# A two-layer transformer trunk with mixed attention and a squared-ReLU MLP

A Trainium2 kernel in raw Bass, and a series of changes to it. Each change is traced through the code, then its result is given.

The sync engine streams weight pieces into the four-slot ring `w_raw`; the scalar engine copies each piece to `w_hi` and raises `hi_done`, the vector engine stores the remainder in `w_lo` and raises `lo_done`, and the tensor engine multiplies both parts and raises `piece_used`. Transposes go one at a time through `bank_T`, with `t_full` raised when one is written and `t_free` when it has been taken out. Each of the two layers runs `FRONT` projection pieces, with attention slots and transposes placed at given pieces by `STEPS_PE` and `STEPS_SIDE`, then the `N2T` transposes, then four supers of 64 MLP pieces. All order between engines comes from counted semaphores, and the vector engine orders many of its own dependent steps through `dve_own`, counted by `region`, `link` and `close`.

## The inputs

The reference program's inputs, by name, type and shape:

~~~text
x: float32 [1, 256, 2048]
c: float32 [1, 2048]
positions: int32 [1, 256]
ada_w: float32 [2, 2048, 12288]
ada_b: float32 [2, 12288]
norm_mix: float32 [2, 2048]
norm_mlp: float32 [2, 2048]
w_in: float32 [2, 2048, 4956]
fox_b_f: float32 [2, 4]
mla_q_norm: float32 [2, 512]
mla_w_uq: float32 [2, 512, 768]
mla_kv_norm: float32 [2, 256]
mla_w_ukv: float32 [2, 256, 1024]
nsa_pos_k: float32 [2, 32, 128]
nsa_pos_v: float32 [2, 32, 128]
nsa_cmp_k_w1: float32 [2, 4096, 512]
nsa_cmp_k_w2: float32 [2, 512, 128]
nsa_cmp_v_w1: float32 [2, 4096, 512]
nsa_cmp_v_w2: float32 [2, 512, 128]
out_norm: float32 [2, 2048]
w_out: float32 [2, 2048, 2048]
mlp_w1: float32 [2, 2048, 8192]
mlp_w2: float32 [2, 8192, 2048]
final_norm: float32 [2048]
~~~

## The kernel

This version passes the check below. Parts that the changes do not touch are left out, as marked.

~~~python
import numpy as np
from contextlib import ExitStack
import concourse.bass as bass
from concourse import mybir
F32 = mybir.dt.float32
F32R = mybir.dt.float32r
I32 = mybir.dt.int32
ALU = mybir.AluOpType
ACT = mybir.ActivationFunctionType
AX = mybir.AxisListType
P = 128
D = 2048
SEQ = 256
LAYERS = 2
KT = D // P
FF = 4 * D
IN_COLS = 4956
EPS = 1e-6
NEG = -1e30
MLA_SCALE = (128 + 64) ** -0.5
HEAD_SCALE = 128 ** -0.5
THETA = 500000.0
TWO_PI = 2 * np.pi
CHUNKS = [
# ... lines 25 to 47 left out
OUT_ROWS = [4, 6, 0, 2, 8, 10, 12, 14]
def block_of(name, w, p, per):
    if w == "w_out":
        return OUT_ROWS[p + (4 if name in ("wo0b", "wo1b") else 0)]
    return p * per
CI = {c[0]: i for i, c in enumerate(CHUNKS)}
NPIECES = [c[4] // c[5] for c in CHUNKS]
FIRST = [sum(NPIECES[:i]) for i in range(len(CHUNKS))]
FRONT = sum(NPIECES)
SUPERS = 4
MLP_CHUNKS = 8
SUPER = MLP_CHUNKS * 8
PIECES = FRONT + SUPERS * SUPER
RING = 4
PCHUNKS = (len(CHUNKS) + SUPERS * MLP_CHUNKS) // 2
assert FRONT % RING == 0 and SUPER % RING == 0 and len(CHUNKS) % 2 == 0
ADA_N = 1024
ADA_FRONT = 8 * KT
ADA_LAYER = ADA_FRONT + SUPERS * KT
assert ADA_FRONT <= FRONT
ADA_FIRST = SUPERS * KT
FIRST_RING = 8
UNITS = [("slc", h) for h in range(8)] + [("win", h) for h in range(8)] + \
        [("fox", h) for h in range(4)] + [("mla", h) for h in range(4)]
NU = len(UNITS)
SLOTS = list(range(16)) + [None, None] + list(range(16, NU)) + [None, None]
LAST_NSA, LAST_FOX, LAST_MLA = 15, 19, 23
def piece(name, p):
    return FIRST[CI[name]] + p
STEPS_PE = {}
T_LAG = {}
STEPS_SIDE = {}
def pe_at(q, step):
    STEPS_PE.setdefault(q, []).append(step)
def side_at(q, step):
    STEPS_SIDE.setdefault(q, []).append(step)
def t_step(q, name, lag=2):
    pe_at(q, ("T", name))
    T_LAG[name] = lag
# ... lines 87 to 90 left out
for q, name in ((piece("nqb", 2), "nqa0"), (piece("nqb", 4), "nqa1"), (piece("nqb", 6), "cum"),
                (piece("kc", 2), "nqb0"), (piece("kc", 4), "nqb1"), (piece("vc", 2), "nq7"), (piece("vc", 4), "kcT"),
                (piece("vs", 2), "vcT"), (piece("vs", 4), "ks"), (piece("vw", 2), "kw"),
                (piece("ckv", 3), "cq0"), (piece("ckv", 5), "cq1"), (piece("fq", 3), "ckv0"), (piece("fq", 5), "kr"),
                (piece("fk", 0), "fq0"), (piece("fk", 2), "fq1"), (piece("fk", 4), "uq0n"), (piece("fk", 6), "uq0r"),
                (piece("fv", 0), "fk0"), (piece("fv", 2), "fk1"), (piece("fv", 4), "uq1n"), (piece("fv", 6), "uq1r"),
                (piece("cw1", 0), "k0"), (piece("cw1", 2), "k1"),
                (piece("cw1", 20), "ofox0"), (piece("cw1", 22), "ofox1"), (piece("cw1", 24), "hid0"),
                (piece("cw1", 26), "kcmp"), (piece("cw1", 28), "csc"), (piece("cw1", 30), "cpt")):
    t_step(q, name)
side_at(piece("cw1", 18), ("rms", "ofox"))
side_at(piece("cw1", 17), ("hpre", 0))
for s, q in enumerate([piece("vw", 2) + (14 * k) // 5 for k in range(18)]
                      + [piece("cw1", 0) + 3 * k for k in range(10)]):
    pe_at(q, ("slot", s))
    side_at(q + 3, ("slot", s))
assert len(SLOTS) == 28
W = piece("wo0a", 0)
side_at(W, ("rms", "omla"))
t_step(W, "omla0", lag=1)
t_step(W, "omla1", lag=1)
side_at(W + 1, ("hpre", 1))
for q, name in ((W + 2, "hid1"), (W + 3, "vcmp"), (W + 4, "vrep"), (W + 4, "co0"), (W + 4, "co1"), (W + 5, "co2"),
                (W + 5, "co3")):
    t_step(q, name, lag=1)
side_at(W + 6, ("rms", "onsa"))
for name in ("onsa0", "onsa1", "onsa2", "onsa3"):
    t_step(W + 7, name, lag=1)
# ... lines 119 to 123 left out
ADA_AT = []
# ... lines 125 to 131 left out
ADA_NO = {q: n for n, q in enumerate(ADA_AT)}
ADA_BLOCKS = [0, 1, 6, 7, 2, 3, 4, 5]
for b in range(8):
    t_step(ADA_AT[KT * b + KT - 1], f"ada{b}")
GATE_ROWS = [f"gta{j}" for j in range(4)] + [f"gtm{j}" for j in range(4)]
CHUNK_OF = [i for i in range(len(CHUNKS)) for p in range(NPIECES[i])]
N1_PIECES = {f"n1_{k}": [k + 2] for k in range(2, 8)}
N1_PIECES["n1_0"], N1_PIECES["n1_1"] = [], list(range(4))
KINDS = ["evac", "hpre", "T", "slot", "rms", "diag"]
# ... lines 141 to 150 left out
T_NAMES = N1T + [s[1] for q in range(FRONT) for s in STEPS_PE.get(q, []) if s[0] == "T"] + N2T
T_NO = {n: i for i, n in enumerate(T_NAMES)}
T_FRONT = len(T_NAMES)
T_SUPER = 9
T_LAYER = T_FRONT + SUPERS * T_SUPER
T_PROLOGUE = 4 + 4
PACKS = 4
Y_NAMES = [f"n1y{j}" for j in range(4)] + ["nqa", "nqb", "kc", "vc", "vs", "cq", "ckv", "fq", "uq0",
                                           "fk", "uq1", "kv0", "kv1"] + [f"n2y{j}" for j in range(4)]
Y_NO = {n: i for i, n in enumerate(Y_NAMES)}
Y_FRONT = len(Y_NAMES)
Y_LAYER = Y_FRONT + SUPERS * 4
Y_LAST_T = {"nqa": "nqa1", "fq": "fq1", "fk": "fk1", "cq": "cq1", "ckv": "kr", "nqb": "nqb1", "uq0": "uq0r",
# ... lines 164 to 167 left out
Y_LAST_SPLIT = {"cq": "cq1", "ckv": "ckv0"}
# ... lines 169 to 171 left out
SPLIT_NAMES = [n for n in T_NAMES if n[:2] in ("n1", "n2") or n in
               ("cq0", "cq1", "ckv0", "kcT", "vcT", "ofox0", "ofox1", "omla0", "omla1",
                "onsa0", "onsa1", "onsa2", "onsa3")]
SPLIT_NO = {n: i for i, n in enumerate(SPLIT_NAMES)}
SPLIT_FRONT = len(SPLIT_NAMES)
SPLIT_LAYER = SPLIT_FRONT + SUPERS * 8
RMS_NAMES = ["n1", "cq", "ckv", "ofox", "omla", "onsa", "n2"]
RMS_NO = {n: i for i, n in enumerate(RMS_NAMES)}
RMS_LAYER = len(RMS_NAMES)
GAINS = 54
G_MIX, G_MLP, G_OUT, G_Q, G_KV = 0, 16, 32, 48, 52
DVE_PROLOGUE, DVE_FRONT, DVE_SUPER = 30, 260, 20
def trunk(nc, x, c, positions, inv_freq, ada_w, ada_b, norm_mix, norm_mlp, w_in, fox_b_f, mla_q_norm, mla_w_uq,
          mla_kv_norm, mla_w_ukv, nsa_pos_k, nsa_pos_v, cmp_k_w1, cmp_k_w2, cmp_v_w1, cmp_v_w2,
          out_norm, w_out, mlp_w1, mlp_w2, final_norm, out):
    with ExitStack() as ctx:
        def sb(name, shape, dt=F32):
            return ctx.enter_context(nc.sbuf_tensor(name, shape, dt))
        def sem(name):
            return ctx.enter_context(nc.semaphore(name))
        X = sb("X", [P, 2, D])
# ... lines 193 to 231 left out
        cmx, csum = small[:, 112:128], small[:, 128:144]
        def area(at, n):
            return arena[:, at:at + n]
        FQ = area(0, 1024).rearrange("p (h t) -> p h t", h=4)
        FK = area(1024, 1024).rearrange("p (h t) -> p h t", h=4)
        FV = area(2048, 1024).rearrange("p (m n) -> p m n", m=2)
        KS = area(4864, 512).rearrange("p (g t) -> p g t", g=2)
        KW = area(5376, 512).rearrange("p (g t) -> p g t", g=2)
        VS = area(5888, 512).rearrange("p (m n) -> p m n", m=2)
        VW = area(6400, 512).rearrange("p (m n) -> p m n", m=2)
        MQ = area(3072, 1024).rearrange("p (h t) -> p h t", h=4)
        MQR = area(4096, 512).rearrange("p (a t) -> p a t", a=2)
        MKR = area(4608, 256)
        MK = area(4864, 1024).rearrange("p (h t) -> p h t", h=4)
        MV = area(5888, 1024).rearrange("p (m n) -> p m n", m=2)
        NQ = area(6912, 2048).rearrange("p (h t) -> p h t", h=8)
        ONSA = area(8960, 2048).rearrange("p (h m n) -> p h m n", h=8, m=2)
# ... lines 249 to 260 left out
        VBD = area(4864, 1024).rearrange("p (h n) -> p h n", h=8)
        GTA = area(6912, 2048)
        GTM = area(1024, 2048)
        FNB = area(6912, 2048)
        O_FOX = area(0, 1024).rearrange("p (h m n) -> p h m n", h=4, m=2)
        O_MLA = area(3072, 1024).rearrange("p (h m n) -> p h m n", h=4, m=2)
        uflat_hi = uT_hi[:, :, :].rearrange("p k t -> p (k t)")
        uflat_lo = uT_lo[:, :, :].rearrange("p k t -> p (k t)")
        BLK = [uflat_hi[:, 1536:1536 + 33 * 64], uflat_lo[:, 1536:1536 + 33 * 64]]
# ... lines 270 to 272 left out
        acc = [ctx.enter_context(nc.psum_tensor(f"acc{i}", [P, 2, 512], F32)) for i in range(2)]
        bank_S = ctx.enter_context(nc.psum_tensor("bank_S", [P, 4, P], F32))
        bank_PT = ctx.enter_context(nc.psum_tensor("bank_PT", [P, 4, P], F32))
        bank_O = ctx.enter_context(nc.psum_tensor("bank_O", [P, 2, SEQ], F32))
        bank_T = ctx.enter_context(nc.psum_tensor("bank_T", [P, 2, SEQ], F32))
# ... lines 278 to 317 left out
        def layer_t(l, n):
            return l * T_LAYER + T_PROLOGUE + n + 1
        def used(l, q):
            return l * PIECES + q + 1 + RING
        def chunk_done(l, name):
            return used(l, FIRST[CI[name]] + NPIECES[CI[name]] - 1)
        def y_slot(n):
            return ybuf[:, n % 2]
        def v_half(n, t):
            return ybuf[:, n % 2, :, 256 * t:256 * t + 256]
        block = ctx.enter_context(nc.Block())
        @block.sync
        def _(sp):
            def ada_tile(at, first_row, col, n):
                row, col = sp.snap(first_row), sp.snap(col)
                sp.wait_ge(ada_used, at + n + FIRST_RING - 1)
                sp.dma_start(ada_raw[:, n % 2, :], ada_dram[bass.ds(row, P), bass.ds(col, ADA_N)]
                             ).then_inc(ada_landed[n % 2], 16)
            with sp.Fori(0, SUPERS) as b:
                for kt in range(KT):
                    col = sp.snap(b * ADA_N)
                    sp.wait_ge(ada_used, b * KT + kt + 1)
                    sp.dma_start(first_raw[:, kt % FIRST_RING, :], ada_dram[kt * P:kt * P + P, bass.ds(col, ADA_N)]
                                 ).then_inc(first_landed[kt % FIRST_RING], 16)
            def put(at, q, weights, row, nk, col, n):
                if type(col) is int:
                    width = weights.shape[1]
# ... lines 345 to 347 left out
                else:
                    row, col = sp.snap(row), sp.snap(col)
                    src = weights[bass.ds(row, nk * P), bass.ds(col, n)]
                sp.wait_ge(lo_done, at + q + 1)
                sp.dma_start(w_raw[:, q % RING, 0:nk, 0:n], src.rearrange("(k p) n -> p k n", p=P)
                             ).then_inc(raw_landed[q % RING], 16)
            with sp.Fori(0, LAYERS) as l:
                for i, (name, w, c0, n, kts, per) in enumerate(CHUNKS):
                    for p in range(NPIECES[i]):
# ... lines 357 to 368 left out
                        if q == piece("cw1", 24):
                            sp.wait_ge(s_oev, l * NU + LAST_FOX + 1)
                            for j in range(2):
                                sp.dma_start(cw2[j], cw2_dram[j][bass.ds(l * 512, 512), :]
                                             .rearrange("(k p) n -> p k n", p=P)).then_inc(cw2_landed, 16)
                with sp.Fori(0, SUPERS) as s:
                    for ch in range(MLP_CHUNKS):
                        for p in range(8):
# ... lines 377 to 382 left out
                            if q % 4 == 1:
                                ada_tile(l * ADA_LAYER + SUPERS * KT + ADA_FRONT + s * KT,
                                         l * -D + D + (q // 4) * P, s * ADA_N, q // 4)
            sp.wait_ge(sumsq, 2 * LAYERS * RMS_LAYER)
            sp.dma_start(FNB, final_norm.rearrange("(a n) -> a n", a=1).broadcast_to([P, D])).then_inc(fn_landed, 16)
            sp.wait_ge(out_ready, 1)
            sp.dma_start(out_dram, X[:, :, :]).then_inc(stored, 16)
            sp.wait_ge(stored, 16)
        @block.gpsimd
        def _(pool):
            n = 0
            gp = nc.gpsimd
            def link(ins):
                nonlocal n
                n += 1
                ins.then_inc(pool_own, 1)
                pool.wait_ge(pool_own, n)
            def select(out_, fill, base, pattern, mult, op=ALU.is_ge):
                link(gp.affine_select(out=out_, in_=out_, compare_op=op, fill=fill, base=base, pattern=pattern,
                                      channel_multiplier=mult))
            link(gp.memset(ident[:], 0.0))
            select(ident[:], 1.0, 0, [[-1, P]], 1, ALU.not_equal)
            link(gp.memset(nident[:], 0.0))
            select(nident[:], -1.0, 0, [[-1, 4]], 1, ALU.not_equal)
            link(gp.memset(ones[:], 1.0))
            link(gp.memset(mhalf, -0.5))
            link(gp.memset(tri[:], 1.0))
            select(tri[:], 0.0, 0, [[1, P]], -1)
            link(gp.memset(causal[:], 0.0))
            select(causal[:], NEG, 0, [[-1, P]], 1)
            link(gp.memset(cmask[:], 0.0))
            select(cmask[:], NEG, -31, [[P, 2], [-16, 16]], 1)
            link(gp.memset(cmask[:, :, 15:16], NEG))
            link(gp.memset(any_ok[:], 1.0))
            select(any_ok[:], 0.0, -31, [[P, 2]], 1)
            link(gp.memset(bmask[:], 1.0))
            select(bmask[:], 0.0, 0, [[-16, 8]], 1)
            select(bmask[:], 0.0, 15, [[16, 8]], -1)
            link(gp.memset(Rsel[:], 0.0))
            r4 = Rsel[:].rearrange("r (g h n) -> r g h n", g=2, h=4)
            select(r4, 1.0, 0, [[-16, 2], [0, 4], [-1, 16]], 1, ALU.not_equal)
            link(gp.memset(I2[:], 0.0))
            select(I2[:], 1.0, 0, [[-1, 32]], 1, ALU.not_equal)
            select(I2[:], 1.0, -32, [[-1, 32]], 1, ALU.not_equal)
            link(gp.memset(uT_hi[:, 6:16, :].bitcast(F32), 0.0))
            gp.memset(uT_lo[:, 6:16, :].bitcast(F32), 0.0).then_inc(consts, 1)
            with pool.Fori(0, RMS_LAYER * LAYERS + 1) as r:
                pool.wait_ge(meansq, r + 1)
                gp.tensor_tensor(rstd, ms, mhalf, ALU.pow).then_inc(rstd_done, 1)
        @block.scalar
        def _(act):
            a = nc.scalar
            rows = diag[:, :, 0:P]
            for l in range(LAYERS):
                o = l * GAINS
                for v, at, n in ((norm_mix, G_MIX, 16), (norm_mlp, G_MLP, 16), (out_norm, G_OUT, 16),
                                 (mla_q_norm, G_Q, 4), (mla_kv_norm, G_KV, 2)):
                    act.dma_start(rows[o + at:o + at + n, 0, :], v[l].rearrange("(k p) -> k p", p=P)).then_inc(packed, 16)
                act.dma_start(rows[0:96, 1 + l, :], ada_b[l].rearrange("(k p) -> k p", p=P)).then_inc(packed, 16)
                act.dma_start(rows[64 * l:64 * l + 32, 3, :], nsa_pos_k[l]).then_inc(packed, 16)
                act.dma_start(rows[64 * l + 32:64 * l + 64, 3, :], nsa_pos_v[l]).then_inc(packed, 16)
            o = LAYERS * GAINS
            act.dma_start(rows[o:o + KT, 0, :], c[0].rearrange("(k p) -> k p", p=P)).then_inc(packed, 16)
            act.dma_start(rope_b[:, 0:2].bitcast(I32), positions.rearrange("a (m p) -> p (a m)", p=P),
                         allow_slow_non_contiguous=True
                         ).then_inc(loaded, 16)
            act.dma_start(rope_b[:, 32:64], inv_freq.broadcast_to([P, 32])).then_inc(loaded, 16)
            act.dma_start(fbias[:, :, :].rearrange("p l h -> p (l h)"),
                         fox_b_f.rearrange("(a l) h -> a (l h)", a=1).broadcast_to([P, LAYERS * 4])).then_inc(loaded, 16)
            act.dma_start(X[:, :, :], x_dram).then_inc(x_landed, 16)
            act.wait_ge(t_free, 1)
            a.activation(silu_c[:], gcols[:, LAYERS * GAINS:], ACT.Exp, scale=-1.0).then_inc(silu_e, 1)
            act.wait_ge(ang_ready, 1)
            a.activation(cos[:], cos[:], ACT.Sin)
            a.activation(sin[:], sin[:], ACT.Sin).then_inc(trig_done, 1)
            def hi(at, q, nk, n):
                act.wait_ge(raw_landed[q % RING], landed_value(at, q))
                act.wait_ge(piece_used, at[0] * PIECES + at[1] * SUPER + at[2] + q + 1)
                a.activation(w_hi[:, q % RING, 0:nk, 0:n], w_raw[:, q % RING, 0:nk, 0:n], ACT.Copy).then_inc(hi_done, 1)
            def landed_value(at, q):
                return 16 * (at[0] * (PIECES // RING) + at[1] * (SUPER // RING) + at[2] // RING + q // RING + 1)
            def square_sum(l, name, srcs, junks):
                r = l * RMS_LAYER + (RMS_NO[name] if name != "final" else 0)
                for m in range(2):
                    if m:
                        act.wait_ge(sumsq, 2 * r + 1)
                    a.activation(junks[m], srcs[m], ACT.Square, accum_out=ss[:, m:m + 1]).then_inc(sumsq, 1)
            def split_hi(l, name, v, dst):
                act.wait_ge(t_free, layer_t(l, T_NO[name]))
                a.activation(dst, v, ACT.Copy).then_inc(v_hi, 1)
            def turn_out(l, name, dst, n, scale=1.0):
                act.wait_ge(t_full, layer_t(l, T_NO[name]))
                a.activation(dst, T512[:, 0:n], ACT.Copy, scale=scale).then_inc(t_free, 1)
            def flat(ap):
                return ap.rearrange("p a t -> p (a t)")
            def t_out(l, name):
                if name in ("nqa0", "nqa1", "nqb0", "nqb1", "nq7"):
                    h0, n = {"nqa0": (0, 2), "nqa1": (2, 1), "nqb0": (3, 2), "nqb1": (5, 2), "nq7": (7, 1)}[name]
                    turn_out(l, name, flat(NQ[:, h0:h0 + n, :]), n * SEQ, HEAD_SCALE)
                elif name in ("fq0", "fq1"):
                    j = int(name[-1])
                    turn_out(l, name, flat(FQ[:, 2 * j:2 * j + 2, :]), 512, HEAD_SCALE)
                elif name in ("fk0", "fk1"):
                    j = int(name[-1])
                    turn_out(l, name, flat(FK[:, 2 * j:2 * j + 2, :]), 512)
                elif name in ("uq0n", "uq1n"):
                    j = int(name[2])
                    turn_out(l, name, flat(MQ[:, 2 * j:2 * j + 2, :]), 512, MLA_SCALE)
                elif name in ("uq0r", "uq1r"):
                    turn_out(l, name, MQR[:, int(name[2]), :], SEQ, MLA_SCALE)
                elif name in ("k0", "k1"):
                    j = int(name[-1])
                    turn_out(l, name, flat(MK[:, 2 * j:2 * j + 2, :]), 512)
                elif name == "kr":
                    turn_out(l, name, MKR, SEQ)
                elif name == "ks":
                    turn_out(l, name, flat(KS), 512)
                elif name == "kw":
                    turn_out(l, name, flat(KW), 512)
                elif name in ("cq0", "cq1"):
                    j = int(name[-1])
                    split_hi(l, name, v_half(Y_NO["cq"], j), uT_hi[:, 2 * j:2 * j + 2, :])
                elif name == "ckv0":
                    split_hi(l, name, v_half(Y_NO["ckv"], 0), uT_hi[:, 4:6, :])
                elif name in ("kcT", "vcT"):
                    j = ("kcT", "vcT").index(name)
                    split_hi(l, name, blk, BLK[j][:, 0:2048].rearrange("p (l r) -> p l r", l=32)[:, :, 0:32])
                elif name in ("ofox0", "ofox1"):
                    j = int(name[-1])
                    split_hi(l, name, FQ[:, 2 * j:2 * j + 2, :], hT_hi[:, 4 + 2 * j:6 + 2 * j, :])
                elif name in ("omla0", "omla1"):
                    j = int(name[-1])
                    split_hi(l, name, MQ[:, 2 * j:2 * j + 2, :], hT_hi[:, 2 * j:2 * j + 2, :])
                elif name.startswith("onsa"):
                    j = int(name[-1])
                    split_hi(l, name, ONSA_T[:, 2 * j:2 * j + 2, :], hT_hi[:, 8 + 2 * j:10 + 2 * j, :])
                elif name.startswith("n1_") or name.startswith("n2_"):
                    k = int(name[3:])
                    split_hi(l, name, v_half(Y_NO[name[0:2] + "y0"] + k // 2, k % 2), hT_hi[:, 2 * k:2 * k + 2, :])
                elif name in ("hid0", "hid1"):
                    j = int(name[-1])
                    act.wait_ge(gelu_in, l * 2 + j + 1)
                    a.activation(ht, ht, ACT.Tanh, scale=float(np.sqrt(2 / np.pi))).then_inc(gelu_t, 1)
                elif name == "csc":
                    act.wait_ge(cmp_x, l + 1)
                    a.activation(cs, cs, ACT.Exp).then_inc(cmp_e, 1)
                elif name == "cpt":
                    turn_out(l, name, flat(cpt), 256)
                elif name[:3] in ("gta", "gtm"):
                    j = int(name[-1])
                    dst = GTA if name[:3] == "gta" else GTM
                    act.wait_ge(t_full, layer_t(l, T_NO[name]))
                    a.activation(dst[:, 512 * j:512 * j + 512], T512, ACT.Copy).then_inc(t_free, 1)
            def slot(l, s):
                u = SLOTS[s]
                b = SLOTS[s - 1] if s >= 1 else None
# ... lines 539 to 548 left out
            ONSA_T = area(8960, 2048).rearrange("p (h t) -> p h t", h=8)
            def rms(l, name):
                act.wait_ge(rms_src, l * RMS_LAYER + RMS_NO[name] + 1)
                if name in ("n1", "n2"):
                    srcs, junks = [X[:, m, :] for m in range(2)], [junk_y] * 2
                elif name == "cq":
                    srcs, junks = [y_slot(Y_NO["cq"])[:, m, 0:512] for m in range(2)], [junk[:, 0:512]] * 2
                elif name == "ckv":
                    srcs, junks = [y_slot(Y_NO["ckv"])[:, m, 0:256] for m in range(2)], [junk[:, 0:256]] * 2
                elif name == "onsa":
                    srcs = [ONSA[:, :, m, :] for m in range(2)]
                    junks = [junk_y[:, 0:1024].rearrange("p (h n) -> p h n", h=8)] * 2
                else:
                    o = O_FOX if name == "ofox" else O_MLA
                    srcs = [o[:, :, m, :] for m in range(2)]
                    junks = [junk_y[:, 0:512].rearrange("p (h n) -> p h n", h=4)] * 2
                square_sum(l, name, srcs, junks)
            def side_piece(l, q):
                i = CHUNK_OF[q]
                hi((l, 0, 0), q, CHUNKS[i][5], CHUNKS[i][3])
                for kind, what in STEPS_SIDE.get(q, []):
# ... lines 570 to 579 left out
                        a.activation(lfb, lfb, ACT.Exp, scale=-1.0).then_inc(fe, 1)
                        act.wait_ge(fe, 2 * l + 1)
                        a.activation(lfb, lfb, ACT.Ln, bias=1.0).then_inc(fe, 1)
                    elif kind == "evac" and what == "vw":
                        act.wait_ge(gate_in, l + 1)
                        a.activation(gates[:, :, :, :], gates[:, :, :, :], ACT.Exp, scale=-1.0).then_inc(gate_e, 1)
                    elif kind == "hpre":
                        act.wait_ge(piece_used, used(l, piece("cw1", 15 + 16 * what)))
                        if what:
                            act.wait_ge(t_full, layer_t(l, T_NO["hid0"]))
                        a.activation(hpre, acc[CI["cw1"] % 2][0:64, what, :], ACT.Copy
                                     ).then_inc(acc_free[CI["cw1"] % 2] if what else hpre_done, 1)
            def mlp_part(l, s, end):
                at = (l, s, FRONT)
                for q in range(2, end):
                    ch, p = q // 8, q % 8
                    hi(at, q, 2, 512)
                    j = ch - 1
                    if 0 <= j < 4:
                        ydone = l * Y_LAYER + Y_FRONT + s * 4 + j
                        splits = l * SPLIT_LAYER + SPLIT_FRONT + s * 8
                        tdone = l * T_LAYER + T_PROLOGUE + T_FRONT + s * T_SUPER + 2 * j
                        if p == 1:
                            act.wait_ge(piece_used, l * PIECES + s * SUPER + FRONT + 8 * ch + RING)
                            if j == 0:
                                act.wait_ge(acc_free[1], l * PCHUNKS + s * 4 + len(CHUNKS) // 2 + 1)
                            if j >= 2:
                                act.wait_ge(split_done, splits + 2 * (j - 1))
                            a.activation(y_slot(j)[:, :, :], acc[j % 2][:, :, :], ACT.Relu).then_inc(y_full, 1)
                            act.wait_ge(y_full, ydone + 1)
                            act.sem_inc(acc_free[j % 2], 1)
                        if p in (3, 5):
                            t = (p - 3) // 2
                            act.wait_ge(t_full, tdone + t + 1)
                            a.activation(v_half(j, t), bank_T[:, :, :], ACT.Square).then_inc(t_free, 1)
                            act.wait_ge(t_free, tdone + t + 1)
                            kt = 4 * j + 2 * t
                            a.activation(uT_hi[:, kt:kt + 2, :], v_half(j, t), ACT.Copy).then_inc(v_hi, 1)
            with act.Fori(0, LAYERS) as l:
                rms(l, "n1")
                for n in N1T:
                    t_out(l, n)
                    for q in N1_PIECES[n]:
                        side_piece(l, q)
                for q in range(N1_PIECES[N1T[-1]][-1] + 1, FRONT):
                    side_piece(l, q)
                rms(l, "n2")
                for n in N2T:
                    t_out(l, n)
                    if n in ("n2_6", "n2_7"):
                        hi((l, 0, FRONT), N2T.index(n) - 6, 2, 512)
                with act.Fori(0, SUPERS - 1) as s:
                    mlp_part(l, s, SUPER + 2)
                mlp_part(l, SUPERS - 1, SUPER)
            act.wait_ge(rms_src, LAYERS * RMS_LAYER + 1)
            square_sum(LAYERS, "final", [X[:, m, :] for m in range(2)], [junk_y] * 2)
        @block.vector
        def _(dve):
            v = nc.vector
            own = [0, 0]
            def link(ins):
                own[0] += 1
                ins.then_inc(dve_own, 1)
                dve.wait_ge(dve_own, own[1] + own[0])
            def region(base, count):
                own[0], own[1] = 0, base
                return count
            def close(count):
                assert own[0] <= count, own
                if count > own[0]:
                    dve.sem_inc(dve_own, count - own[0])
            def bc(ap, axis, n):
                ap = ap.unsqueeze(axis)
                shape = list(ap.shape)
                shape[axis] = n
                return ap.broadcast_to(shape)
# ... lines 656 to 658 left out
            dve.wait_ge(t_full, 1)
            v.tensor_copy(gcols[:], T512[:, 0:LAYERS * GAINS + KT]).then_inc(t_free, 1)
            for l in range(LAYERS):
                dve.wait_ge(t_full, 2 + l)
                v.tensor_copy(bcols[:, l, :], T512[:, 0:96]).then_inc(t_free, 1)
            dve.wait_ge(t_full, 4)
            v.tensor_copy(posT[:].rearrange("p l k s -> p (l k s)"), T512[:, 0:P]).then_inc(t_free, 1)
            dve.wait_ge(silu_e, 1)
            link(v.tensor_scalar_add(silu_c[:], silu_c[:], 1.0))
            link(v.reciprocal(silu_c[:], silu_c[:]))
            dve.wait_ge(t_free, 1)
            link(v.tensor_tensor(silu_c[:], silu_c[:], gcols[:, LAYERS * GAINS:], ALU.mult))
            dve.wait_ge(loaded, 48)
            pos_i = rope_b[:, 0:2].bitcast(I32)
            freq = rope_b[:, 32:64]
# ... lines 674 to 678 left out
            MAGIC = 1.5 * 2 ** 23
# ... lines 680 to 697 left out
            last.then_inc(ang_ready, 1)
            def ada_tile(kt, raw, tiles):
                if kt == 0:
                    ins = v.tensor_scalar(ada_acc[:], raw, silu_c[:, 0:1], None, ALU.mult)
                else:
                    dve.wait_ge(ada_used, tiles + FIRST_RING)
                    ins = v.scalar_tensor_tensor(ada_acc[:], raw, silu_c[:, kt:kt + 1], ada_acc[:], ALU.mult, ALU.add)
                ins.then_inc(ada_used, 1)
            def ada_out(dst, bias, t_value):
                dve.wait_ge(t_full, t_value)
                v.tensor_tensor(dst, T512[:, 0:8], bias, ALU.add).then_inc(t_free, 1)
            dve.wait_ge(x_landed, 16)
            dve.sem_inc(rms_src, 1)
            with dve.Fori(0, SUPERS) as b:
                for kt in range(KT):
                    if kt == 0:
                        dve.wait_ge(t_full, b + PACKS)
                    dve.wait_ge(first_landed[kt % FIRST_RING], 16 * (b * (KT // FIRST_RING) + kt // FIRST_RING + 1))
                    ada_tile(kt, first_raw[:, kt % FIRST_RING, :], b * KT + kt)
                cols = bass.ds(dve.snap(b * 8), 8)
                ada_out(ada_A[:, cols], bcols[:, 0, cols], b + PACKS + 1)
            close(count)
            dve.wait_ge(trig_done, 1)
            def lo(at, q, nk, n):
                dve.wait_ge(hi_done, at + q + 1)
                v.tensor_tensor(w_lo[:, q % RING, 0:nk, 0:n], w_raw[:, q % RING, 0:nk, 0:n],
                                w_hi[:, q % RING, 0:nk, 0:n].bitcast(F32), ALU.subtract).then_inc(lo_done, 1)
            def rope(x1, x2, cs_, sn_, ta, tb):
                v.tensor_tensor(ta, x1, sn_, ALU.mult)
# ... lines 727 to 738 left out
            def mean_square(l, name, width):
                r = l * RMS_LAYER + (RMS_NO[name] if name != "final" else 0)
                dve.wait_ge(sumsq, 2 * r + 2)
                v.tensor_scalar(ms, ss, 1.0 / width, EPS, ALU.mult, ALU.add).then_inc(meansq, 1)
                dve.wait_ge(rstd_done, r + 1)
            def free_y(l, name):
                k = Y_NO[name]
                if k >= 2:
                    before = Y_NAMES[k - 2]
                    dve.wait_ge(t_full, layer_t(l, T_NO[Y_LAST_T[before]]))
                    if before in Y_LAST_SPLIT:
                        dve.wait_ge(split_done, l * SPLIT_LAYER + SPLIT_NO[Y_LAST_SPLIT[before]] + 1)
            def scaled(l, name, width):
                y = y_slot(Y_NO[name])
                mean_square(l, name, width)
                for m in range(2):
                    last = v.tensor_scalar(y[:, m, 0:width], y[:, m, 0:width], rstd[:, m:m + 1], None, ALU.mult)
                return last
            def evac(l, name):
                i = CI[name]
                a_ = acc[i % 2]
                dve.wait_ge(piece_used, chunk_done(l, name))
                y = y_slot(Y_NO[name]) if name in Y_NO else None
                if y is not None:
# ... lines 763 to 848 left out
            def residual(a_, gate, j, done):
                tmp = ybuf[:, 0]
                link(v.tensor_tensor(tmp[:, :, :], a_[:, :, :], bc(gate[:, 512 * j:512 * j + 512], 1, 2), ALU.mult))
                xs = X[:, :, 512 * j:512 * j + 512]
                v.tensor_tensor(xs, xs, tmp[:, :, :], ALU.add).then_inc(done, 1)
            def y_value(l, name):
                return l * Y_LAYER + Y_NO[name] + 1
            def fbias_l(l):
                return g_fb[:, 0:4]
# ... lines 858 to 869 left out
            ONSA_T = area(8960, 2048).rearrange("p (h t) -> p h t", h=8)
            def t_out(l, name):
# ... lines 872 to 877 left out
                elif name in ("kcT", "vcT"):
# ... lines 879 to 892 left out
                    B = BLK[j][:, 0:2048].rearrange("p (s r) -> p s r", s=32)
# ... lines 894 to 950 left out
                elif name[:2] == "co":
# ... lines 952 to 954 left out
                    o = ONSA[:, 4 * half:4 * half + 4, m, :]
                    v.tensor_tensor(o, o, T512.rearrange("p (h n) -> p h n", h=4), ALU.add).then_inc(t_free, 1)
                elif name[:3] in ("gta", "gtm"):
                    n = GATE_ROWS.index(name) + 2
# ... lines 959 to 961 left out
            def fill_norm(l, which, j):
                name = f"{which}y{j}"
                if j >= 2:
                    free_y(l, name)
                y = y_slot(Y_NO[name])
                for m in range(2):
                    ins = v.tensor_scalar(y[:, m, :], X[:, m, 512 * j:512 * j + 512], rstd[:, m:m + 1], None, ALU.mult)
                ins.then_inc(y_full, 1)
            def norm_o(l, name):
                o, width = {"ofox": (O_FOX, 512), "omla": (O_MLA, 512), "onsa": (ONSA, 1024)}[name]
                if name == "onsa":
                    dve.wait_ge(t_free, layer_t(l, T_NO["co3"]))
                dve.sem_inc(rms_src, 1)
                mean_square(l, name, width)
# ... lines 976 to 978 left out
            def diagonals(l, n):
                col = (0 if n < 4 else 48) + 4 * (n % 4)
                for k in range(4):
                    ins = v.tensor_scalar(diag[:, 2 + n % 2, 128 * k:128 * k + 128], ident[:],
                                          ada_B[:, col + k:col + k + 1], None, ALU.mult)
                ins.then_inc(diag_done, 1)
            def slot(l, s):
                e = SLOTS[s - 2] if s >= 2 else None
                if e is not None:
# ... lines 988 to 1003 left out
                if u is not None:
# ... lines 1005 to 1007 left out
                    v.tensor_reduce(nmax[:, u % 4, 1:2], bank_S[:, 1:3, :].rearrange("p a t -> p (a t)"), AX.X,
                                    ALU.max, negate=True).then_inc(s_max, 1)
            def side_piece(l, q):
                i = CHUNK_OF[q]
# ... lines 1012 to 1023 left out
                if q in ADA_NO:
                    n = ADA_NO[q]
                    dve.wait_ge(ada_landed[n % 2], 16 * (l * (ADA_LAYER // 2) + n // 2 + 1))
                    ada_tile(n % KT, ada_raw[:, n % 2, :], l * ADA_LAYER + ADA_FIRST + n)
            def mlp_piece(l, s, q):
                lo(l * PIECES + FRONT + s * SUPER, q, 2, 512)
                if q % 4 == 1:
                    n = q // 4
                    dve.wait_ge(ada_landed[n % 2], 16 * (l * (ADA_LAYER // 2) + s * (KT // 2) + (ADA_FRONT + n) // 2 + 1))
                    ada_tile(n % KT, ada_raw[:, n % 2, :], l * ADA_LAYER + ADA_FIRST + ADA_FRONT + s * KT + n)
            def mlp_part(l, s, end):
                count = region(l * (DVE_FRONT + SUPERS * DVE_SUPER) + DVE_PROLOGUE + DVE_FRONT + s * DVE_SUPER,
                               DVE_SUPER)
                at = l * PIECES + FRONT + s * SUPER
                for q in range(2, end):
                    if q == SUPER - 1:
                        cols, bias_cols = dve.snap(s * 8), dve.snap(l * -96 + s * 8 + 96)
                        ada_out(ada_A[:, bass.ds(cols, 8)],
                                bcols[:].rearrange("p l n -> p (l n)")[:, bass.ds(bias_cols, 8)],
                                l * T_LAYER + T_PROLOGUE + T_FRONT + (s + 1) * T_SUPER)
                    mlp_piece(l, s, q)
                    j, p = q // 8 - 1, q % 8
                    if 0 <= j < 4 and p in (3, 5):
                        t = (p - 3) // 2
                        kt = 4 * j + 2 * t
                        splits = l * SPLIT_LAYER + SPLIT_FRONT + s * 8 + 2 * j + t
                        dve.wait_ge(v_hi, splits + 1)
                        v.tensor_tensor(uT_lo[:, kt:kt + 2, :], v_half(j, t), uT_hi[:, kt:kt + 2, :].bitcast(F32),
                                        ALU.subtract).then_inc(split_done, 1)
                    if 4 <= j and p == 1:
                        dve.wait_ge(piece_used, at + 8 * (j + 1) + RING)
                        residual(acc[j % 2], GTM, j - 4, acc_free[j % 2])
                if end == SUPER:
                    dve.wait_ge(piece_used, at + SUPER + RING)
                    residual(acc[1], GTM, 3, acc_free[1])
                close(count)
            with dve.Fori(0, LAYERS) as l:
# ... lines 1061 to 1073 left out
                        side_piece(l, q)
                for q in range(N1_PIECES[N1T[-1]][-1] + 1, FRONT):
                    side_piece(l, q)
                link(v.tensor_scalar_add(mscale[:], ada_B[:, 32:48], 1.0))
                v.tensor_tensor(mscale[:], mscale[:], g[:, G_MLP:G_MLP + 16], ALU.mult)
                evac(l, "wo3")
                dve.wait_ge(acc_free[1], l * PCHUNKS + len(CHUNKS) // 2 + 1)
                dve.sem_inc(rms_src, 1)
                mean_square(l, "n2", D)
                fill_norm(l, "n2", 0)
                for n in N2T:
                    t_out(l, n)
                    if n in ("n2_6", "n2_7"):
                        mlp_piece(l, 0, N2T.index(n) - 6)
                close(count)
                with dve.Fori(0, SUPERS - 1) as s:
                    mlp_part(l, s, SUPER + 2)
                mlp_part(l, SUPERS - 1, SUPER)
                dve.wait_ge(acc_free[1], l * PCHUNKS + len(CHUNKS) // 2 + SUPERS * 4 + 1)
                dve.sem_inc(rms_src, 1)
            mean_square(LAYERS, "final", D)
            dve.wait_ge(fn_landed, 16)
            for m in range(2):
                ins = v.scalar_tensor_tensor(X[:, m, :], X[:, m, :], rstd[:, m:m + 1], FNB, ALU.mult, ALU.mult)
            ins.then_inc(out_ready, 1)
        @block.tensor
        def _(pe):
            pe.sem_inc(piece_used, RING)
            pe.sem_inc(acc_free[0], 1)
            pe.sem_inc(acc_free[1], 1)
            pe.wait_ge(consts, 1)
            pe.wait_ge(packed, 16 * (8 * LAYERS + 1))
            for n, rows in enumerate((LAYERS * GAINS + KT, 96, 96, P)):
                if n:
                    pe.wait_ge(t_free, n)
                pe.transpose(T512[:, 0:rows], diag[0:rows, n, 0:P], ident[0:rows, 0:rows]).then_inc(t_full, 1)
            def t_begin(t):
                pe.wait_ge(t_free, t)
            def ada_sum(t, tiles):
                t_begin(t)
# ... lines 1114 to 1117 left out
            with pe.Fori(0, SUPERS) as b:
                ada_sum(b + PACKS, b * KT + KT)
            def product(a_, at, q, p, n, per, st_hi, st_lo, k0, first, last):
                pe.wait_ge(lo_done, at + q + 1 + RING)
                for k in range(per):
                    wh, wl = w_hi[:, q % RING, k, 0:n], w_lo[:, q % RING, k, 0:n]
                    kt = k0 + k
                    for m in range(2):
# ... lines 1126 to 1129 left out
                        mm = pe.matmul(o, st_hi[:, kt, tok], wl, start=False, stop=last and k == per - 1)
                mm.then_inc(piece_used, 1)
            def turn(l, t, blocks, ready=None):
                t_begin(t)
# ... lines 1134 to 1139 left out
            def from_y(l, name, cols):
                y = y_slot(Y_NO[name])
                return [[y[:, m, c0:c0 + P] for m in range(2)] for c0 in cols]
            Y_SOURCE = {"nqa0": ("nqa", (0, 128)), "nqa1": ("nqa", (256,)), "fq0": ("fq", (0, 128)),
# ... lines 1144 to 1150 left out
            def t_in(l, name):
# ... lines 1152 to 1168 left out
                elif name == "cum":
# ... lines 1170 to 1172 left out
                    pe.matmul(bank_T[0:4, 0, 128:256], lf[:, 0, :], ones[:], start=True, stop=False)
                    pe.matmul(bank_T[0:4, 0, 128:256], lf[:, 1, :], tri[:], start=False, stop=True).then_inc(t_full, 1)
                elif name in ("hid0", "hid1"):
                    t_begin(t)
                    if name == "hid0":
                        pe.wait_ge(hpre_done, l + 1)
                    else:
                        pe.wait_ge(acc_free[CI["cw1"] % 2], l * PCHUNKS + CI["cw1"] // 2 + 2)
                    for j in range(4):
                        mm = pe.matmul(T512[:, 32 * j:32 * j + 32], hpre[:, P * j:P * j + P], I2[:], start=True, stop=True)
# ... lines 1183 to 1196 left out
                elif name == "vrep":
                    t_begin(t)
                    pe.matmul(T512[:, 0:128], Rsel[:], vcmp, start=True, stop=True).then_inc(t_full, 1)
                elif name == "csc":
                    t_begin(t)
# ... lines 1202 to 1213 left out
                elif name[:2] == "co":
                    m, half = int(name[2:]) // 2, int(name[2:]) % 2
                    t_begin(t)
                    pe.matmul(T512, cpt[:, m, :], VBD[:, 4 * half:4 * half + 4, :].rearrange("p h n -> p (h n)"),
                              start=True, stop=True).then_inc(t_full, 1)
                else:
                    n = GATE_ROWS.index(name)
# ... lines 1221 to 1343 left out
_INS = ["x", "c", "positions", "inv_freq", "ada_w", "ada_b", "norm_mix", "norm_mlp", "w_in", "fox_b_f", "mla_q_norm",
        "mla_w_uq", "mla_kv_norm", "mla_w_ukv", "nsa_pos_k", "nsa_pos_v", "nsa_cmp_k_w1", "nsa_cmp_k_w2",
        "nsa_cmp_v_w1", "nsa_cmp_v_w2", "out_norm", "w_out", "mlp_w1", "mlp_w2", "final_norm"]
def kernel(**inputs):
# ... lines 1348 to 1352 left out
    for name in _INS:
        a = freq if name == "inv_freq" else np.ascontiguousarray(inputs[name])
        arrays[f"in_{name}"] = a
        args.append(nc.dram_tensor(f"in_{name}", a.shape, mybir.dt.from_np(a.dtype), kind="ExternalInput").ap())
    args.append(nc.dram_tensor("result", (1, SEQ, D), F32, kind="ExternalOutput").ap())
# ... lines 1358 to 1361 left out
~~~

## The check

Each version is built for the chip and then run in the instruction-level simulator with its race detector on. The run must end, and the outputs must be finite and agree with the reference within bounds. A version can fail by a data race (a PSUM bank conflict among them), a semaphore race, a deadlock, NaN or inf, wrong values, a read of memory that it has not written, or a refusal by the build. The simulator fills memory that was never written with NaN and refuses most reads of bytes that still belong to an earlier tile.

## Change 1, to the kernel above

This one passes the check and is taken as given; some later changes start from it.

~~~diff
--- before.py
+++ after.py
@@ -100,10 +100,11 @@
     t_step(q, name)
 side_at(piece("cw1", 18), ("rms", "ofox"))
 side_at(piece("cw1", 17), ("hpre", 0))
-for s, q in enumerate([piece("vw", 2) + (14 * k) // 5 for k in range(18)]
+for s, q in enumerate([piece("vw", 3) + (14 * k) // 5 for k in range(18)]
                       + [piece("cw1", 0) + 3 * k for k in range(10)]):
+    lag = 2 if s < 18 else 3
     pe_at(q, ("slot", s))
-    side_at(q + 3, ("slot", s))
+    side_at(q + lag, ("slot", s))
 assert len(SLOTS) == 28
 W = piece("wo0a", 0)
 side_at(W, ("rms", "omla"))
@@ -328,6 +329,24 @@
         block = ctx.enter_context(nc.Block())
         @block.sync
         def _(sp):
+            rows = diag[:, :, 0:P]
+            for l in range(LAYERS):
+                o = l * GAINS
+                for v, at, n in ((norm_mix, G_MIX, 16), (norm_mlp, G_MLP, 16), (out_norm, G_OUT, 16),
+                                 (mla_q_norm, G_Q, 4), (mla_kv_norm, G_KV, 2)):
+                    sp.dma_start(rows[o + at:o + at + n, 0, :], v[l].rearrange("(k p) -> k p", p=P)).then_inc(packed, 16)
+                sp.dma_start(rows[0:96, 1 + l, :], ada_b[l].rearrange("(k p) -> k p", p=P)).then_inc(packed, 16)
+                sp.dma_start(rows[64 * l:64 * l + 32, 3, :], nsa_pos_k[l]).then_inc(packed, 16)
+                sp.dma_start(rows[64 * l + 32:64 * l + 64, 3, :], nsa_pos_v[l]).then_inc(packed, 16)
+            o = LAYERS * GAINS
+            sp.dma_start(rows[o:o + KT, 0, :], c[0].rearrange("(k p) -> k p", p=P)).then_inc(packed, 16)
+            sp.dma_start(rope_b[:, 0:2].bitcast(I32), positions.rearrange("a (m p) -> p (a m)", p=P),
+                         allow_slow_non_contiguous=True
+                         ).then_inc(loaded, 16)
+            sp.dma_start(rope_b[:, 32:64], inv_freq.broadcast_to([P, 32])).then_inc(loaded, 16)
+            sp.dma_start(fbias[:, :, :].rearrange("p l h -> p (l h)"),
+                         fox_b_f.rearrange("(a l) h -> a (l h)", a=1).broadcast_to([P, LAYERS * 4])).then_inc(loaded, 16)
+            sp.dma_start(X[:, :, :], x_dram).then_inc(x_landed, 16)
             def ada_tile(at, first_row, col, n):
                 row, col = sp.snap(first_row), sp.snap(col)
                 sp.wait_ge(ada_used, at + n + FIRST_RING - 1)
@@ -432,24 +451,6 @@
         @block.scalar
         def _(act):
             a = nc.scalar
-            rows = diag[:, :, 0:P]
-            for l in range(LAYERS):
-                o = l * GAINS
-                for v, at, n in ((norm_mix, G_MIX, 16), (norm_mlp, G_MLP, 16), (out_norm, G_OUT, 16),
-                                 (mla_q_norm, G_Q, 4), (mla_kv_norm, G_KV, 2)):
-                    act.dma_start(rows[o + at:o + at + n, 0, :], v[l].rearrange("(k p) -> k p", p=P)).then_inc(packed, 16)
-                act.dma_start(rows[0:96, 1 + l, :], ada_b[l].rearrange("(k p) -> k p", p=P)).then_inc(packed, 16)
-                act.dma_start(rows[64 * l:64 * l + 32, 3, :], nsa_pos_k[l]).then_inc(packed, 16)
-                act.dma_start(rows[64 * l + 32:64 * l + 64, 3, :], nsa_pos_v[l]).then_inc(packed, 16)
-            o = LAYERS * GAINS
-            act.dma_start(rows[o:o + KT, 0, :], c[0].rearrange("(k p) -> k p", p=P)).then_inc(packed, 16)
-            act.dma_start(rope_b[:, 0:2].bitcast(I32), positions.rearrange("a (m p) -> p (a m)", p=P),
-                         allow_slow_non_contiguous=True
-                         ).then_inc(loaded, 16)
-            act.dma_start(rope_b[:, 32:64], inv_freq.broadcast_to([P, 32])).then_inc(loaded, 16)
-            act.dma_start(fbias[:, :, :].rearrange("p l h -> p (l h)"),
-                         fox_b_f.rearrange("(a l) h -> a (l h)", a=1).broadcast_to([P, LAYERS * 4])).then_inc(loaded, 16)
-            act.dma_start(X[:, :, :], x_dram).then_inc(x_landed, 16)
             act.wait_ge(t_free, 1)
             a.activation(silu_c[:], gcols[:, LAYERS * GAINS:], ACT.Exp, scale=-1.0).then_inc(silu_e, 1)
             act.wait_ge(ang_ready, 1)
@@ -626,11 +627,33 @@
                 rms(l, "n2")
                 for n in N2T:
                     t_out(l, n)
-                    if n in ("n2_6", "n2_7"):
-                        hi((l, 0, FRONT), N2T.index(n) - 6, 2, 512)
-                with act.Fori(0, SUPERS - 1) as s:
-                    mlp_part(l, s, SUPER + 2)
-                mlp_part(l, SUPERS - 1, SUPER)
+                with act.Fori(0, SUPERS) as s:
+                    at = (l, s, FRONT)
+                    for ch in range(MLP_CHUNKS):
+                        for p in range(8):
+                            q = ch * 8 + p
+                            hi(at, q, 2, 512)
+                            j = ch - 1
+                            if 0 <= j < 4:
+                                ydone = l * Y_LAYER + Y_FRONT + s * 4 + j
+                                splits = l * SPLIT_LAYER + SPLIT_FRONT + s * 8
+                                tdone = l * T_LAYER + T_PROLOGUE + T_FRONT + s * T_SUPER + 2 * j
+                                if p == 1:
+                                    act.wait_ge(piece_used, l * PIECES + s * SUPER + FRONT + 8 * ch + RING)
+                                    if j == 0:
+                                        act.wait_ge(acc_free[1], l * PCHUNKS + s * 4 + len(CHUNKS) // 2 + 1)
+                                    if j >= 2:
+                                        act.wait_ge(split_done, splits + 2 * (j - 1))
+                                    a.activation(y_slot(j)[:, :, :], acc[j % 2][:, :, :], ACT.Relu).then_inc(y_full, 1)
+                                    act.wait_ge(y_full, ydone + 1)
+                                    act.sem_inc(acc_free[j % 2], 1)
+                                if p in (3, 5):
+                                    t = (p - 3) // 2
+                                    act.wait_ge(t_full, tdone + t + 1)
+                                    a.activation(v_half(j, t), bank_T[:, :, :], ACT.Square).then_inc(t_free, 1)
+                                    act.wait_ge(t_free, tdone + t + 1)
+                                    kt = 4 * j + 2 * t
+                                    a.activation(uT_hi[:, kt:kt + 2, :], v_half(j, t), ACT.Copy).then_inc(v_hi, 1)
             act.wait_ge(rms_src, LAYERS * RMS_LAYER + 1)
             square_sum(LAYERS, "final", [X[:, m, :] for m in range(2)], [junk_y] * 2)
         @block.vector
@@ -1083,9 +1106,9 @@
                 fill_norm(l, "n2", 0)
                 for n in N2T:
                     t_out(l, n)
-                    if n in ("n2_6", "n2_7"):
-                        mlp_piece(l, 0, N2T.index(n) - 6)
                 close(count)
+                mlp_piece(l, 0, 0)
+                mlp_piece(l, 0, 1)
                 with dve.Fori(0, SUPERS - 1) as s:
                     mlp_part(l, s, SUPER + 2)
                 mlp_part(l, SUPERS - 1, SUPER)
~~~

## Change 2, on top of change 1

~~~diff
--- before.py
+++ after.py
@@ -1106,9 +1106,9 @@
                 fill_norm(l, "n2", 0)
                 for n in N2T:
                     t_out(l, n)
+                    if n in ("n2_6", "n2_7"):
+                        mlp_piece(l, 0, N2T.index(n) - 6)
                 close(count)
-                mlp_piece(l, 0, 0)
-                mlp_piece(l, 0, 1)
                 with dve.Fori(0, SUPERS - 1) as s:
                     mlp_part(l, s, SUPER + 2)
                 mlp_part(l, SUPERS - 1, SUPER)
~~~

The change moves the vector engine's `mlp_piece` calls for MLP pieces 0 and 1 back into the `N2T` loop, after `n2_6` and `n2_7`. Two things are to be checked: whether the `hi_done` counts that `lo` waits for can be reached while the vector engine stands at that point, and whether the `ada_landed` and `ada_used` counts of piece 1 still match the sync engine's order.

`mlp_piece(l, 0, 0)` opens with `lo`, which waits for `hi_done` at `l * PIECES + FRONT + 1`. On the scalar engine `side_piece` runs `hi` once for each front piece, so in layer 0 the count is `FRONT` when its `N2T` loop starts. That loop holds only `t_out(l, n)`; the next `hi` is the one for `q = 0` inside `with act.Fori(0, SUPERS) as s:`, behind `t_out` of `n2_7`.

That `t_out` is `split_hi`, which waits for `t_free` at `layer_t(l, T_NO["n2_7"])` and does not empty `bank_T` itself. The Trainium skill's PSUM page denies GpSimd and DMA any PSUM access and TensorE any read, so the emptying is the vector engine's `t_out` of `n2_7`. The vector engine stands before it, in `lo` after `n2_6`. The circle is closed: `lo` lacks one `hi_done`, that `hi` lies behind `split_hi`, `split_hi` lacks one `t_free`, and that `t_free` lies behind `lo`.

Piece 1's ada tile is number `192 * (l + 1)` on both the sync and the vector engine, so those counts agree, but the vector engine never reaches it. Layer 0 deadlocks.

Verdict: it deadlocks.

Result: the version deadlocked.

~~~text
DeadlockException: Deadlock detected!
simulate(): machine quiescent with 8 timeline(s) still parked — deadlock:
  Core 0: DVE waits for ACT, ACT waits for DVE.
  The program has branches, so an instruction said to be still to come may never run.
  Core 0: DVE is stuck at I-8438 (TensorTensor, kernel.py:746): hi_done (Sem107) is 160 and must be >= 161. ACT I-3504 (Activation, kernel.py:462) adds 1 on each pass of its loop, and ACT is stuck in that loop at I-4928; 223 more instructions would add to it.
  Core 0: ACT is stuck at I-4928 (Activation, kernel.py:473): t_free (Sem124) is 82 and must be >= 83. DVE I-5675 (TensorScalarPtr, kernel.py:888) adds 1 on each pass of its loop, and DVE is stuck in that loop at I-8438; 84 more instructions would add to it.
[cut]
~~~

## Change 3, on top of change 1

This one passes the check and is taken as given; a later change starts from it.

~~~diff
--- before.py
+++ after.py
@@ -590,32 +590,6 @@
                             act.wait_ge(t_full, layer_t(l, T_NO["hid0"]))
                         a.activation(hpre, acc[CI["cw1"] % 2][0:64, what, :], ACT.Copy
                                      ).then_inc(acc_free[CI["cw1"] % 2] if what else hpre_done, 1)
-            def mlp_part(l, s, end):
-                at = (l, s, FRONT)
-                for q in range(2, end):
-                    ch, p = q // 8, q % 8
-                    hi(at, q, 2, 512)
-                    j = ch - 1
-                    if 0 <= j < 4:
-                        ydone = l * Y_LAYER + Y_FRONT + s * 4 + j
-                        splits = l * SPLIT_LAYER + SPLIT_FRONT + s * 8
-                        tdone = l * T_LAYER + T_PROLOGUE + T_FRONT + s * T_SUPER + 2 * j
-                        if p == 1:
-                            act.wait_ge(piece_used, l * PIECES + s * SUPER + FRONT + 8 * ch + RING)
-                            if j == 0:
-                                act.wait_ge(acc_free[1], l * PCHUNKS + s * 4 + len(CHUNKS) // 2 + 1)
-                            if j >= 2:
-                                act.wait_ge(split_done, splits + 2 * (j - 1))
-                            a.activation(y_slot(j)[:, :, :], acc[j % 2][:, :, :], ACT.Relu).then_inc(y_full, 1)
-                            act.wait_ge(y_full, ydone + 1)
-                            act.sem_inc(acc_free[j % 2], 1)
-                        if p in (3, 5):
-                            t = (p - 3) // 2
-                            act.wait_ge(t_full, tdone + t + 1)
-                            a.activation(v_half(j, t), bank_T[:, :, :], ACT.Square).then_inc(t_free, 1)
-                            act.wait_ge(t_free, tdone + t + 1)
-                            kt = 4 * j + 2 * t
-                            a.activation(uT_hi[:, kt:kt + 2, :], v_half(j, t), ACT.Copy).then_inc(v_hi, 1)
             with act.Fori(0, LAYERS) as l:
                 rms(l, "n1")
                 for n in N1T:
~~~

## Change 4, to the kernel above

~~~diff
--- before.py
+++ after.py
@@ -1083,9 +1083,9 @@
                 fill_norm(l, "n2", 0)
                 for n in N2T:
                     t_out(l, n)
-                    if n in ("n2_6", "n2_7"):
-                        mlp_piece(l, 0, N2T.index(n) - 6)
                 close(count)
+                mlp_piece(l, 0, 0)
+                mlp_piece(l, 0, 1)
                 with dve.Fori(0, SUPERS - 1) as s:
                     mlp_part(l, s, SUPER + 2)
                 mlp_part(l, SUPERS - 1, SUPER)
~~~

The change moves the vector engine's `mlp_piece` calls for MLP pieces 0 and 1 from inside the `N2T` loop to after `close(count)`. Two things are to be checked: whether no engine needs the `lo_done` of those pieces before the vector engine finishes the `N2T` transposes, and whether the `dve_own` count stays right with `mlp_piece` outside the closed region.

`lo_done` is waited for in `put`, at `at + q + 1`, and in `product`, at `at + q + 1 + RING`. With `RING` 4, the `lo` of pieces 0 and 1 gates the loads of MLP pieces 4 and 5 and the two pieces' own products, which work on the input that the `N2T` transposes deliver. Piece 1 already stood behind `t_out` of `n2_7`, so the call that crosses that transpose is piece 0's.

The transpose of `n2_7` begins with `t_begin`, a wait on `t_free`. The scalar engine runs `hi` for piece 0 after `n2_6` and for piece 1 after `n2_7`; `hi` waits for `raw_landed` and for `piece_used` of front pieces `FRONT - 4` and `FRONT - 3`. It therefore passes both, and `hi_done` reaches `FRONT + 2` in layer 0 without either `lo`.

`mlp_piece` consists of `lo`, which raises `lo_done`, and `ada_tile`, which raises `ada_used`; neither calls `link`. `close(count)` fills `dve_own` to `l * 340 + 290`, exactly the base that `region` sets in `mlp_part` for `s = 0`. Both waits and counts hold.

Verdict: it passes the check.

Result: the version passed the check.

## Change 5, on top of change 3

~~~diff
--- before.py
+++ after.py
@@ -100,11 +100,10 @@
     t_step(q, name)
 side_at(piece("cw1", 18), ("rms", "ofox"))
 side_at(piece("cw1", 17), ("hpre", 0))
-for s, q in enumerate([piece("vw", 3) + (14 * k) // 5 for k in range(18)]
+for s, q in enumerate([piece("vw", 2) + (14 * k) // 5 for k in range(18)]
                       + [piece("cw1", 0) + 3 * k for k in range(10)]):
-    lag = 2 if s < 18 else 3
     pe_at(q, ("slot", s))
-    side_at(q + lag, ("slot", s))
+    side_at(q + 3, ("slot", s))
 assert len(SLOTS) == 28
 W = piece("wo0a", 0)
 side_at(W, ("rms", "omla"))
~~~

The change restores the earlier slot schedule, with the first 18 slots starting at `piece("vw", 2)` and every slot's side step three pieces after its tensor step. Two things are to be checked: whether the operands of the first slots are complete when the tensor engine reads them, and whether slot and transpose waits at lags of 3 and 2 pieces can all be met.

`piece("vw", 2) + x + 3` and `piece("vw", 3) + x + 2` name one piece, so no slot entry of `STEPS_SIDE` moves; only the first 18 tensor steps come one piece earlier. Slot 0 lands on `piece("vw", 2)` with the transpose `kw`, which is entered first. A transpose opens with `t_begin`, waiting until every earlier one is freed, among them `ks` and the five `nq` names; their `turn_out` raises `t_free` as it writes `KS` and `NQ`. The score operands of slots 0 to 7 are complete. Their probabilities need the maximum taken from `bank_S` in the unmoved side step, so no product with `VS` runs ahead of it.

`hi` at piece r waits for the product of piece r - 4. Offsets `(14 * k) // 5` lie 2 or 3 apart. Among the moved slots, where each listed transpose has lag 2, a slot on piece q can lack slot s - 1, whose side step is at q + 1 or earlier; a transpose on q can lack one from q - 1 or earlier, freed by q + 1. Both need product q - 3, already issued, and side steps up to q + 1 wait for tensor steps up to q - 1. No such wait points forward, and the kernel above passes with this same front schedule.

Verdict: it passes the check.

Result: the version passed the check.
